# A change to a kernel

A Trainium2 kernel in raw Bass. Each change is traced through the code before it is run; then its result is given, and at the end why.

## The inputs

From the reference program:

~~~python
D_MODEL = 1024
BATCH = 1
SEQ = 128
DEPTH = 2
DEC_BATCH = 1
DEC_SEQ = 256
PAST_LEN = 128
GRID_W = 64
C_CONV = 256
CONV_W = 31
C_FNO = 256
FNO_GROUPS = 4
FNO_GW = C_FNO // FNO_GROUPS
N_HEADS = 8
HEAD_DIM = 64
C_RWKV = N_HEADS * HEAD_DIM
G_RANK = 128
W_RANK = 64
A_RANK = 64
N_DIR = 2
N_BRANCH = 3
D_FF = 2816
N_EXPERTS = 8
TOP_K = 2
D_FF_E = 1408
N_DENSE = (DEPTH + 1) // 2
N_MOE = DEPTH // 2
RMS_EPS = 1e-6
LN_EPS = 1e-5
GN_EPS = 64e-5
OFF_CONV = 0
OFF_FNO = OFF_CONV + 2 * C_CONV
OFF_RWKV = OFF_FNO + C_FNO
N_SHIFT = 3 * C_RWKV + G_RANK + N_DIR * (W_RANK + A_RANK)
OFF_GATE = OFF_RWKV + N_SHIFT
D_IN = OFF_GATE + N_BRANCH * D_MODEL
kernel_name = "hybrid_conv_fnet_rwkv7_diffusion_step"
~~~

The reference program's inputs, by name, type and shape:

~~~text
x_prompt: float32 [1, 128, 1024]
x_sample: float32 [1, 256, 1024]
state_rwkv: float32 [1, 2, 2, 8, 64, 64]
c: float32 [1, 1024]
c_ctx: float32 [1024]
norm1: float32 [2, 1024]
norm2: float32 [2, 1024]
w_ada: float32 [2, 1024, 6144]
b_ada: float32 [2, 6144]
w_in: float32 [2, 1024, 5760]
dw_w: float32 [2, 31, 256]
dw_b: float32 [2, 256]
conv_ln_g: float32 [2, 256]
conv_ln_b: float32 [2, 256]
w_conv_out: float32 [2, 256, 1024]
w_fno_out: float32 [2, 256, 1024]
shift_mu: float32 [2, 1920]
g_up: float32 [2, 128, 512]
dec_w0: float32 [2, 2, 512]
dec_up: float32 [2, 2, 64, 512]
iclr_a0: float32 [2, 2, 512]
iclr_up: float32 [2, 2, 64, 512]
k_k: float32 [2, 512]
k_a: float32 [2, 512]
r_k: float32 [2, 8, 64]
gn_g: float32 [2, 512]
gn_b: float32 [2, 512]
w_rwkv_out: float32 [2, 512, 1024]
w_o: float32 [2, 1024, 1024]
ffn_w_gate: float32 [1, 1024, 2816]
ffn_w_up: float32 [1, 1024, 2816]
ffn_w_down: float32 [1, 2816, 1024]
w_router: float32 [1, 1024, 8]
b_router: float32 [1, 8]
moe_w_gate: float32 [1, 8, 1024, 1408]
moe_w_up: float32 [1, 8, 1024, 1408]
moe_w_down: float32 [1, 8, 1408, 1024]
final_norm: float32 [1024]
~~~

## The kernel

This version passes the check below. Parts that the changes do not touch are left out, as marked.

~~~python
from contextlib import ExitStack
import numpy as np
import concourse.bass as bass
from concourse import mybir
P = 128
DM, DEPTH = 1024, 2
TP, TS = 128, 256
T = TP + TS
SEG = ((0, TP), (TP, T))
KD = DM // P
GRID, CONV_W = 64, 31
CC, CF, CR = 256, 256, 512
HD, NH = 64, 8
# ... lines 14 to 23 left out
NE, DE, KE = 8, 1408, 11
CHUNKS = ((0, 512), (512, 512), (1024, 384))
DOWN = ((0, 4), (4, 4), (8, 3))
GATHER_AT = (29, 32)
E_PIECES = [(which, 2 * k, 2, c0, n) for c0, n in CHUNKS for which in ("moe_w_gate", "moe_w_up") for k in range(KD // 2)]
E_PIECES += [("moe_w_down", k, 1, 0, DM) for k in range(KE - 1)]
# ... lines 30 to 35 stand in the diff
NJOB = 16
DECAY = float(np.exp(-0.5))
F32 = mybir.dt.float32
FILL = 4
F32R = mybir.dt.float32r
I32 = mybir.dt.int32
# ... lines 42 to 45 left out
def tables():
    i = np.arange(P)
    out = {}
    out["ident"] = np.eye(P)
    out["ones"] = np.ones((P, P))
    out["before"] = (i[:, None] < i[None, :]) * 1.0
    out["iota"] = np.tile(np.arange(P), (P, 1))
    out["code"] = np.tile(np.arange(24), (P, 1))
# ... lines 54 to 83 left out
    at, n = {}, 0
    for k, v in tables().items():
        at[k] = (n, v.shape[1])
        n += v.shape[1]
    return at, n
VEC = {
# ... lines 90 to 95 left out
R_CW, R_RK, R_CNT, R_SL, R_FL, R_PS, R_JL, R_TM = 180, 252, 276, 284, 356, 372, 388, 408
# ... lines 97 to 113 left out
def e_transposes(pe, s, transpose, psum, eprod, i, c):
    pe.wait_ge(s("e_prod"), i * 3 + 3 + c + 1)
    if c == 2:
        pe.wait_ge(s("e_pT_rest"), i * 3 + 1)
    k0, kn = DOWN[c]
    for k in range(kn):
        last = transpose(psum[6 + c % 2][:, k * P:(k + 1) * P], eprod[:, (k0 + k) * P:(k0 + k + 1) * P])
    last.then_inc(s("e_pT_full"), 1)
def e_turned(psum, parts_, c):
# ... lines 123 to 130 stand in the diff
def build(nc, dram, outs, marks):
    yp, ys, new_state = outs
    tcol, ncols = table_columns()
    with ExitStack() as ctx:
        TOTAL = 52992 - 80
        base = (nc.sbuf_base + 31) // 32 * 32
        ctx.enter_context(nc.sbuf_tensor("arena", [P, TOTAL], F32))
        psum = [ctx.enter_context(nc.psum_tensor(f"bank{i}", [P, 512], F32)) for i in range(8)]
        used = {}
        def cut(name, start, n):
            used[name] = (start, start + n)
            assert start + n <= TOTAL, (name, start + n)
            return nc.alloc_sbuf_tensor_at(name, [P, n], F32, offset=base + 4 * start, align_bytes=4)[:, :]
        def parts(name, w, k, *starts):
            return [nc.alloc_sbuf_tensor_at(f"{name}_{part}", [P, k * w], F32R, offset=base + 4 * start, align_bytes=4)[:, :]
# ... lines 146 to 160 left out
        hT = cut("hT", o, KD * T).rearrange("p (k t) -> p k t", k=KD); o += KD * T
        low_end = o
        second = cut("second", o, ncols - n_first); o += ncols - n_first
        RING, SLOT = 6, 4 * 256
# ... lines 165 to 176 left out
        BK = cut("BK", o, 2 * NM * T).rearrange("p (k m t) -> p k m t", k=2, m=NM)
# ... lines 178 to 214 left out
        at_ = lambda name: used[name][0]
        merged = [cut(f"merged{k}", at_("Tt") + (4 + k) * T if k < 4 else at_("kk") + (k - 4) * T, T) for k in range(KD)]
        h_parts = {
# ... lines 218 to 220 left out
            "merged": parts("merged", T, KD, at_("z"), at_("z") + KD * T),
            "prod": parts("prod", T, KF, at_("z"), ffn_at),
        }
        assert at_("z") + 2 * KD * T <= used["cvT"][1]
        NSLOT = 3
        w_parts = [parts(f"weights{i}", P, 4, at_("St") + 1024 * i, at_("St") + 1024 * i + 512) for i in range(NSLOT)]
        o = low_end
        htok = cut("htok", o, 3 * DM).rearrange("p (j d) -> p j d", j=3)
        hT_parts = parts("htoken", DM, 3, o, o + 3 * DM); o += 6 * DM
        hG = parts("hG", P, KD, o, o + DM); o += 2 * DM
        eprod = cut("eprod", o, DE); o += DE
        ey = [p_[:, 0, :] for p_ in parts("ey", DM, 1, o, o + DM)]; o += 2 * DM
        eprodT = parts("eprodT", P, KE, o, o + DE); o += 2 * DE
        sel, selT = parts("sel", P, 3, o, o + 3 * P); o += 6 * P
# ... lines 235 to 240 stand in the diff
        brt = cut("brt", o, 8); o += 8
        yacc = cut("yacc", used["hT"][0], 3 * DM).rearrange("p (j d) -> p j d", j=3)
        o = (o + 7) // 8 * 8
        e_raw = [cut(f"e_raw{i}", o + i * DM, DM) for i in range(E_RAW)]; o += E_RAW * DM
        e_w = [[p[:, 0, :] for p in parts(f"e_w{i}", DM, 1, o + 2 * i * DM, o + (2 * i + 1) * DM)] for i in range(E_PARTS)]
        assert o + 2 * E_PARTS * DM <= TOTAL
# ... lines 247 to 249 left out
        ident, ones, heads, before, iota = (tab(k) for k in ("ident", "ones", "heads", "before", "iota"))
# ... lines 251 to 275 left out
        def sem(name):
            if name not in sems:
                sems[name] = Sem(name)
            return sems[name]
        def at(name, *key):
            return sem(name).h, marks.get((name,) + key, 1)
        class Counts:
            def __init__(self, steps):
                self.steps = steps
            def up(self, name, *key, by=1):
                s = sem(name)
                s.n += by
                marks[(name,) + key] = s.n
                if by == 1:
                    self.last = (s.h, s.n)
                return s.h, by
            def step(self):
                return self.up(self.steps)
            def read(self, *job):
                name = f"bank_free{marks.get(('bank',) + job, 0)}"
                self.last = at(name, *job)
                return sem(name).h, 1
            def fill(self, *job):
                return self.up(f"bank_full{marks[('bank',) + job]}", *job)
            def latest(self):
                return self.last
        def bank(*job):
            return psum[marks.get(("bank",) + job, 0)]
        def filled(*job):
            return at(f"bank_full{marks.get(('bank',) + job, 0)}", *job)
        def drained(*job):
            return at(f"bank_free{marks.get(('bank',) + job, 0)}", *job)
# ... lines 308 to 372 left out
        def _(sp):
            S = Counts("sync_step")
            for n, (key, (src, k, w), last) in enumerate(blocks):
                if key[0] == "z" and key[2:] == (0, 0):
                    l = key[1]
                    if l > 0:
                        sp.wait_ge(*filled("gup", l - 1, 3))
                    for i, src_ in enumerate((dram["dec_up"][l].rearrange("d r c -> (d r) c"),
                                              dram["iclr_up"][l].rearrange("d r c -> (d r) c"), dram["g_up"][l])):
                        sp.dma_start(low[:, i, :], src_).then_inc(*S.up("low_in", l, by=16))
                if n >= RING:
                    prev = blocks[n - RING][2]
                    if blocks[n - RING][0] in last_piece:
                        sp.wait_ge(*at("rest_ready", *last_piece[blocks[n - RING][0]]))
                    elif prev[0] == "ada":
                        sp.wait_ge(*at("block_used", *prev))
                    else:
                        sp.wait_ge(*filled(*prev))
                dst = ring[n % RING][:, 0:k * w].rearrange("p (k n) -> p k n", k=k)
                sp.dma_start(dst, src).then_inc(*S.up(f"block_in{n % RING}", *key, by=16))
            sp.wait_ge(*at("h2_ready", 1))
            sp.wait_ge(*filled("o", 1, 7))
            sp.wait_ge(*at("out_stored", "state", 1, 1))
            def expert_weights(e, job):
                for n, (name, k0, kn, c0, w) in enumerate(E_PIECES):
                    if n >= E_RAW and job is None:
                        sp.wait_ge(sem("e_rest").h, n - E_RAW + 1)
                    elif n >= E_RAW:
                        sp.wait_ge(sem("e_rest").h, job * NPC + n - E_RAW + 1)
                    elif job is not None:
# ... lines 403 to 421 stand in the diff
                marks[(f"bank_free{b}",) + job] = uses[b]
                prev_job[b] = job
            def begin(*job, use=None):
                b = jobs[0] % 4 if use is None else use
                jobs[0] += use is None
                marks[("bank",) + job] = b
                if b in prev_job:
                    pe.wait_ge(*at(f"bank_free{b}", *prev_job[b]))
                used_for(b, *job)
                return psum[b]
            def transpose(out, src, n=P):
                return pe.transpose(out, src, ident[0:n, 0:n])
            def mm(out, lhsT, rhs, start, stop):
                return pe.matmul(out, lhsT, rhs, start=start, stop=stop)
# ... lines 436 to 441 left out
            def vectors(l):
# ... lines 443 to 446 left out
                last.then_inc(*E.fill("vec", l))
            vectors(0)
            pe.wait_ge(*at("x_in"))
            for k in range(KD):
# ... lines 451 to 453 left out
                last.then_inc(*E.fill("xt", k))
# ... lines 455 to 457 left out
            def norm_sum(l, which):
# ... lines 459 to 463 left out
                last.then_inc(*E.fill("norm", l, which))
# ... lines 465 to 476 left out
            def dense(job, phase, l, first=False):
# ... lines 478 to 489 left out
                last.then_inc(*E.fill(*job))
# ... lines 491 to 513 left out
            for l in range(DEPTH):
# ... lines 515 to 588 left out
                for d in range(2):
# ... lines 590 to 595 left out
                    for cp in range(NCP):
                        for i in range(3 if d == 0 else 2):
                            b = begin("tok", l, d, cp, i)
                            for m in range(NM):
                                src = (BK[:, i, m, :] if i < 2 else z[:, 8 + m, :])[:, cp * P:(cp + 1) * P]
# ... lines 601 to 711 left out
                    for cp in range(NCP):
# ... lines 713 to 727 left out
                        last.then_inc(*E.fill("Y", l, d, cp))
                    b = begin("sf", l, d)
                    pe.wait_ge(*drained("S", l, d, 1 - d))
                    for m in range(NM):
                        last = transpose(b[0:64, m * P:(m + 1) * P], Sfin[:, m, :])
                    last.then_inc(*E.fill("sf", l, d))
# ... lines 734 to 736 left out
                def gates(pos, src, kn):
                    b_ = BRANCHES[pos]
                    for m in range(KD):
# ... lines 740 to 743 left out
                        tile(b[:, 0:T], lambda k: wb(k, m % 2), lambda k: src[:, k, :], kn).then_inc(*E.fill("br", l, b_, m))
# ... lines 745 to 747 left out
                for m in range(2):
                    pe.wait_ge(*drained("fno2", l, m))
# ... lines 750 to 752 left out
                for cp in range(NCP):
# ... lines 754 to 758 left out
                    last.then_inc(*E.fill("yt", l, cp))
                for m in range(NM):
# ... lines 761 to 763 left out
                    mm(b[:, 0:T], heads, tmp4[1][:, m * T:(m + 1) * T], True, True).then_inc(*E.fill("bon", l, m))
                for m in range(NM):
                    b = begin("gup", l, m)
                    mm(b[:, 0:T], low[:, 2, m * P:(m + 1) * P], z[:, 12, :], True, True).then_inc(*E.fill("gup", l, m))
                for m in range(NM):
                    pe.wait_ge(*drained("gup", l, m))
# ... lines 770 to 775 left out
                if l % 2 == 0:
# ... lines 777 to 781 left out
                    for i in range(KF):
                        pe.wait_ge(*at("prod_rest", l, i))
                        for half in range(2):
                            key = ("fd", l, i, half)
                            pe.wait_ge(*at("rest_ready", *key))
                            for m in range(4):
                                last = three(psum[4 * half + m][:, 0:T], w_parts[piece_at[key] % NSLOT], h_parts["prod"], m, i, i == 0, i == KF - 1)
# ... lines 789 to 810 stand in the diff
                for i in range(j + 1):
                    mm(b[:, j * NE:(j + 1) * NE], before if i == j else ones, ch[:, i * NE:(i + 1) * NE], i == 0, i == j)
# ... lines 813 to 824 stand in the diff
                wr, wl = e_w[n % E_PARTS]
                for k in range(kn):
                    for c0 in range(0, w, 512):
                        cols_ = slice(k * w + c0, k * w + min(w, c0 + 512))
                        out, start, stop = k_out(k0 + k, c0)
                        out = out[:, 0:cols_.stop - cols_.start]
                        mm(out, x[0][:, k0 + k, :], wr[:, cols_], start, False)
                        mm(out, x[1][:, k0 + k, :], wr[:, cols_], False, False)
                        last = mm(out, x[0][:, k0 + k, :], wl[:, cols_], False, stop)
                last.then_inc(s("e_used"), 1)
            def gather(part):
                for k in range(KD):
                    b = psum[2 - 2 * part + k // 4]
# ... lines 838 to 841 left out
            def slots(i):
                for j in range(3):
                    transpose(psum[4][:, j * P:(j + 1) * P], sel[:, j, :].bitcast(F32))
                for j in range(3):
                    last = mm(psum[5][:, 0:1], sel[:, j, :].bitcast(F32), wsel[:, j:j + 1], j == 0, j == 2)
                last.then_inc(s("e_selT_full"), 1)
            def scatter(i, n_):
                j, half = divmod(n_, 2)
                if n_ == 0:
                    pe.wait_ge(s("e_ey"), i * 2 + 2)
                if n_ >= 2:
                    pe.wait_ge(s("e_sc_done"), i * 6 + n_ - 1)
                cols_ = slice(half * 512, (half + 1) * 512)
# ... lines 855 to 864 stand in the diff
                for c in range(3):
                    pe.wait_ge(s("e_prod"), i * 3 + 3 + (1 if c == 2 else 0))
                    if c == 1:
                        slots(i)
                    for n in range(c * CHUNK_PIECES, (c + 1) * CHUNK_PIECES):
                        which = int(E_PIECES[n][0] == "moe_w_up")
                        e_piece(i, n, hG, lambda k, c0: (psum[2 * (c % 2) + which], k == 0, k == KD - 1))
                        if 2 <= n < 8:
                            scatter(i, n - 2)
                    if c > 0:
                        e_transposes(pe, s, transpose, psum, eprod, i, c - 1)
                for n in range(3 * CHUNK_PIECES, NPC):
                    k0 = E_PIECES[n][1]
# ... lines 878 to 885 left out
                    if n == GATHER_AT[0]:
                        pe.wait_ge(s("e_sel"), i + 2)
# ... lines 888 to 895 left out
            for k in range(KD):
# ... lines 897 to 899 left out
                last.then_inc(*E.fill("ey", k))
            norm_sum(DEPTH, 0)
            pe.wait_ge(*at("h_ready", DEPTH))
            for j in range(3):
                for half in range(2):
# ... lines 905 to 907 left out
                    last.then_inc(*E.fill("yo", j, half))
        @block.scalar
        def _(act):
            E = Counts("act_step")
            a = act.activation
            act.dma_start(first, dram["tables"][:, 0:n_first]).then_inc(*E.up("first_in", by=16))
            def rows_in(l):
                for g in (2 * l, 2 * l + 1):
                    r = 0
                    for name, n in VEC["AB"[g % 2]] + (SHARED if g == 0 else ()):
                        src = dram[name] if r >= sum(n_ for _, n_ in VEC["AB"[g % 2]]) else dram[name][l]
                        act.dma_start(rows[r:r + n, g, :], flat(src).rearrange("(r c) -> r c", c=P))\
                            .then_inc(*E.up(f"rows_in{l}", by=16))
                        r += n
            rows_in(0)
            for j in range(3):
                src = dram["x_prompt"][0] if j == 0 else dram["x_sample"][0][(j - 1) * P:j * P, :]
                act.dma_start(xin[:, j, :], src).then_inc(*E.up("x_in", by=16))
            for l in range(1, DEPTH):
                rows_in(l)
            act.dma_start(second, dram["tables"][:, n_first:ncols]).then_inc(*E.up("second_in", by=16))
            def load_state(l):
                sti = st_in.rearrange("p (h k) -> p h k", h=NH)
                for d in range(2):
                    act.dma_start(sti[64 * d:64 * d + 64, :, :], dram["state_rwkv"][0, l, d].rearrange("h v k -> v h k"))\
                        .then_inc(*E.up("st_in", l, by=16))
# ... lines 934 to 972 left out
            def convert(n):
                key, block, raw, _ = pieces[n]
# ... lines 975 to 978 left out
                if n >= NSLOT:
                    prev, _, _, job = pieces[n - NSLOT]
# ... lines 981 to 1009 left out
            for l in range(DEPTH):
# ... lines 1011 to 1021 left out
                for m in range(6):
                    ahead("cf", l, m)
                    act.wait_ge(*filled("cf", l, m))
                    src = bank("cf", l, m)[:, 0:T]
# ... lines 1026 to 1072 left out
                for d in range(2):
# ... lines 1074 to 1077 left out
                    for cp in range(NCP):
                        for i in range(3 if d == 0 else 2):
                            act.wait_ge(*filled("tok", l, d, cp, i))
                            dst = tok[:, i, cp, :] if i < 2 else vtok[:, cp, :]
# ... lines 1082 to 1098 left out
                    for i, step in enumerate(steps(d)):
# ... lines 1100 to 1103 left out
                        a(Wb[i % 2][q, :], bank("W", l, d, i)[q, :], ACT.Copy).then_inc(*E.read("W", l, d, i))
                    if d == 0:
                        for cp in range(NCP):
                            act.wait_ge(*filled("Y", l, d, cp))
                            a(Y[:, cp, :], bank("Y", l, d, cp)[:, :], ACT.Copy).then_inc(*E.read("Y", l, d, cp))
# ... lines 1109 to 1112 left out
                    a(so, bank("sf", l, d)[0:64, :], ACT.Copy).then_inc(*E.read("sf", l, d))
                    act.wait_ge(*E.latest())
                    act.dma_start(new_state[0, l, d].rearrange("h v k -> v h k"), so.rearrange("p (h k) -> p h k", h=NH))\
                        .then_inc(*E.up("out_stored", "state", l, d, by=16))
# ... lines 1117 to 1121 left out
                for i in range(3 * KD):
# ... lines 1123 to 1127 left out
                    elif i >= 8:
                        act.wait_ge(*drained("br", l, BRANCHES[0], m))
                    a(gsig(i), bank("gate", l, b_, m)[:, 0:T], ACT.Sigmoid).then_inc(*E.read("gate", l, b_, m))
                    if i == 0:
                        act.wait_ge(*drained("cln", l, 0))
# ... lines 1133 to 1136 left out
                    if i == 3:
# ... lines 1138 to 1141 left out
                        a(cq[:, 0, :], bank("cln", l, 1)[:, 0:T], ACT.Sqrt, bias=eps[1e-5], scale=1.0 / CC)\
                            .then_inc(*E.read("cln", l, 1))
# ... lines 1144 to 1146 left out
                    if b_ == 2 and m == 1 and l + 1 < DEPTH:
                        for i in range(NM):
                            act.wait_ge(*drained("gup", l, i))
                        ada_copies(l + 1, (0,))
                    if b_ == 2 and m > 0:
                        act.wait_ge(*at("gated", l, 2, m - 1))
                        a(h_parts["merged"][0][:, m - 1, :], merged[m - 1], ACT.Copy).then_inc(*E.up("m_rounded", l, m - 1))
                act.wait_ge(*at("gated", l, 2, KD - 1))
                a(h_parts["merged"][0][:, KD - 1, :], merged[KD - 1], ACT.Copy).then_inc(*E.up("m_rounded", l, KD - 1))
# ... lines 1156 to 1163 left out
                if l % 2 == 0:
                    for m in range(KF + 1):
                        if m < KF:
                            ahead("fg", l, m)
                            act.wait_ge(*filled("fg", l, m))
                            if m >= 3:
                                act.wait_ge(*drained("fu", l, m - 3))
                            a(fsig[m % 3], bank("fg", l, m)[:, 0:T], ACT.Sigmoid).then_inc(*E.up("fsig_ready", l, m))
                            ahead("fu", l, m)
                        if m > 0:
                            act.wait_ge(*drained("fu", l, m - 1))
                            a(h_parts["prod"][0][:, m - 1, :], fprod[(m - 1) % 3], ACT.Copy)\
                                .then_inc(*E.up("prod_rounded", l, m - 1))
# ... lines 1177 to 1193 stand in the diff
                    a(hG[part][:, 4 * h:4 * h + 4, :], psum[2 - 2 * part + h][:, :].rearrange("p (k s) -> p k s", k=4), ACT.Copy)\
# ... lines 1195 to 1216 stand in the diff
                    a(esig[:, 0:n], psum[2 * (c % 2)][:, 0:n], ACT.Sigmoid).then_inc(s("e_sig"), 1)
                    if c == 0:
                        act.wait_ge(s("e_selT_full"), i + 1)
                        a(selT, psum[4][:, 0:3 * P].rearrange("p (j s) -> p j s", j=3), ACT.Copy).then_inc(s("e_selT"), 1)
# ... lines 1221 to 1233 stand in the diff
            squares(DEPTH, 0)
            root(DEPTH, 0)
            for j in range(3):
                for half in range(2):
                    act.wait_ge(*filled("yo", j, half))
                    a(htok[:, j, half * 512:(half + 1) * 512], bank("yo", j, half)[:, :], ACT.Copy)\
                        .then_inc(*E.read("yo", j, half))
                act.wait_ge(*E.latest())
                dst = yp[0] if j == 0 else ys[0][(j - 1) * P:j * P, :]
                act.dma_start(dst, htok[:, j, :]).then_inc(*E.up("out_stored", "y", j, by=16))
        @block.vector
        def _(dve):
            E = Counts("dve_step")
            tt, ts, stt = dve.tensor_tensor, dve.tensor_scalar, dve.scalar_tensor_tensor
            M, A, SUB = ALU.mult, ALU.add, ALU.subtract
# ... lines 1249 to 1253 left out
            def normed(l, which, scale=None):
                dve.wait_ge(*drained("norm", l, which))
                dve.reciprocal(rs, rs).then_inc(*E.step())
                dve.wait_ge(*E.latest())
                dst = hT if scale is None else sq
# ... lines 1259 to 1277 left out
            def residual(job, l, gate, which):
                for m in range(KD):
                    src = bank(*job(m)) if job(m)[0] != "fdown" else psum[m]
# ... lines 1281 to 1288 left out
                    if job(m)[0] == "fdown":
                        if m < 4:
                            ins.then_inc(sem(f"bank_free{m}").h, 1)
                        else:
                            ins.then_inc(*E.up("fdown_done", l))
                    else:
                        ins.then_inc(*E.read(*job(m)))
            def rest(phase, l, g, src):
                dve.wait_ge(*at("x_rounded", phase, l, g))
                xr, xl = (p[:, 2 * g:2 * g + 2, :] for p in h_parts[phase])
                tt(xl, src, xr.bitcast(F32), SUB).then_inc(*E.up("x_parts", phase, l, g))
# ... lines 1300 to 1323 left out
            for l in range(DEPTH):
# ... lines 1325 to 1370 left out
                def taps(n):
                    for i in range(done_taps[0], min(done_taps[0] + n, 2 * CONV_W)):
                        j, m = divmod(i, 2)
                        dst = cvT[:, m, :].rearrange("p (r t) -> p r t", t=GRID)
                        src, w = glu[:, m, :, j:j + GRID], v("dw_w", l, 2 * j + m)
# ... lines 1376 to 1435 left out
                for d in range(2):
# ... lines 1437 to 1440 left out
                    for cp in range(NCP):
                        for hp in range(NH // 2):
                            dve.wait_ge(*filled("pair", l, d, cp, hp))
                            src = bank("pair", l, d, cp, hp)[:, :].rearrange("p (h w) -> p h w", h=2)
# ... lines 1445 to 1454 left out
                    for lev in range(1, LEVELS):
                        for u in range(NCP):
                            dve.wait_ge(*filled("D", l, d, lev, u))
                            src = bank("D", l, d, lev, u)[:, :].rearrange("p (h w) -> p h w", h=NH)
# ... lines 1459 to 1468 left out
                    for i, step in enumerate(steps(d)):
# ... lines 1470 to 1474 left out
                        for c in sorted(step, key=lambda c: nxt(d, c) == "end"):
# ... lines 1476 to 1481 left out
                            for hh in range(2):
                                r = slice(64 * hh, 64 * hh + 64)
                                dst = Sfin[r, :, :] if n == "end" else St[r, n, :, r]
# ... lines 1485 to 1507 left out
                def gated(pos, m):
# ... lines 1509 to 1512 left out
                    dst = merged[m] if pos == 0 else g
# ... lines 1514 to 1529 left out
                dve.wait_ge(*drained('cln', l, 1))
# ... lines 1531 to 1555 left out
                for cp in range(NCP):
# ... lines 1557 to 1562 left out
                    ins.then_inc(*E.read("yt", l, cp))
                for m in range(NM):
                    dve.wait_ge(*filled("bon", l, m))
                    tt(tmp4[2][:, m * T:(m + 1) * T], bank("bon", l, m)[:, 0:T], z[:, 8 + m, :], M).then_inc(*E.read("bon", l, m))
                dve.wait_ge(*E.latest())
                tt(yT, yT, tmp4[2].rearrange("p (m t) -> p m t", m=NM), A).then_inc(*E.step())
                dve.wait_ge(*E.latest())
                for m in range(NM):
                    dve.wait_ge(*filled("gup", l, m))
                    tt(yT[:, m, :], yT[:, m, :], bank("gup", l, m)[:, 0:T], M).then_inc(*E.read("gup", l, m))
# ... lines 1573 to 1581 left out
                if l % 2 == 0:
                    for g in range(4):
                        rest("ffn", l, g, hT[:, 2 * g:2 * g + 2, :])
                    for m in range(KF):
                        dve.wait_ge(*at("fsig_ready", l, m))
                        dve.wait_ge(*filled("fg", l, m))
                        tt(fsig[m % 3], fsig[m % 3], bank("fg", l, m)[:, 0:T], M).then_inc(*E.read("fg", l, m))
                        dve.wait_ge(*E.latest())
                        dve.wait_ge(*filled("fu", l, m))
                        if m >= 3:
                            dve.wait_ge(*at("prod_rest", l, m - 3))
                        tt(fprod[m % 3], fsig[m % 3], bank("fu", l, m)[:, 0:T], M).then_inc(*E.read("fu", l, m))
                        if m > 0:
                            rest_prod(l, m - 1)
# ... lines 1596 to 1603 stand in the diff
            dve.wait_ge(*E.latest())
            for j in range(3):
                dve.max_index(rt[:, R_IX + 8 * j:R_IX + 8 * j + 8].bitcast(U32), rt[:, R_MX + 8 * j:R_MX + 8 * j + 8],
                                     lg[:, 8 * j:8 * j + 8]).then_inc(*E.step())
            mx = rt[:, R_MX:R_MX + 24].rearrange("p (j e) -> p j e", j=3)
            tt(rt[:, R_D:R_D + 3], mx[:, :, 0], mx[:, :, 1], SUB).then_inc(*E.step())
            dve.wait_ge(*E.latest())
            dve.tensor_copy(rt[:, R_IF:R_IF + 24], rt[:, R_IX:R_IX + 24].bitcast(U32)).then_inc(*E.step())
            dve.wait_ge(*E.latest())
            code8 = tab("code")[:, 0:NE]
            for j in range(3):
                for i in range(2):
                    ts(rt[:, R_OH + 24 * i + 8 * j:R_OH + 24 * i + 8 * j + 8], code8,
# ... lines 1617 to 1626 stand in the diff
                o_ = rt[:, R_OH + 8 * j:R_OH + 8 * j + 8]
                ts(o_, o_, rt[:, R_P + j:R_P + j + 1], None, M).then_inc(*E.step())
            dve.wait_ge(*E.latest())
            for j in range(3):
                for t in range(3):
                    stt(rt[:, R_CW + 24 * j + 8 * t:R_CW + 24 * j + 8 * t + 8],
                               rt[:, R_OH + 24 + 8 * j:R_OH + 24 + 8 * j + 8], rt[:, R_P + 3 + j:R_P + 4 + j],
                               rt[:, R_OH + 8 * j:R_OH + 8 * j + 8], M, A).then_inc(*E.step())
            dve.wait_ge(*filled("rank"))
            rk = rt[:, R_RK:R_RK + 24]
            stt(rk, bank("rank")[:, 0:24], 1.0, rt[:, 0:24], A, M).then_inc(*E.step())
            cnt = rt[:, R_CNT:R_CNT + 8]
            dve.tensor_copy(cnt, bank("rank")[:, 24:32]).then_inc(*E.read("rank"))
            dve.wait_ge(*E.latest())
            for j in range(3):
# ... lines 1642 to 1647 stand in the diff
            dve.wait_ge(*E.latest())
            dve.tensor_tensor_scan(rt[:, R_PS:R_PS + 16], ones[:, 0:16], fl, 0.0, M, A).then_inc(*E.step())
            dve.wait_ge(*E.latest())
            tt(rt[:, R_PS:R_PS + 16], rt[:, R_PS:R_PS + 16], fl, M).then_inc(*E.step())
            jl = rt[:, R_JL:R_JL + 17]
            dve.wait_ge(*E.latest())
            dve.tensor_reduce(jl[:, 0:1], rt[:, R_PS:R_PS + 16], AX.X, ALU.max).then_inc(*E.step())
            dve.wait_ge(*E.latest())
            ts(jl[:, 0:1], jl[:, 0:1], float(NE), None, A).then_inc(*E.step())
            dve.tensor_copy(jl[:, 1:9], code8).then_inc(*E.step())
            for q in range(8):
                o_ = rt[:, R_TM + 16 * q:R_TM + 16 * q + 16]
                stt(o_, rt[:, R_PS:R_PS + 16], float(q + 1), tab("code")[:, 8:24], ALU.is_equal, M).then_inc(*E.step())
            dve.wait_ge(*E.latest())
            dve.tensor_reduce(jl[:, 9:17], rt[:, R_TM:R_TM + 128].rearrange("p (q i) -> p q i", q=8), AX.X, A).then_inc(*E.step())
            dve.wait_ge(*E.latest())
            t1 = rt[:, R_TM:R_TM + 17]
            ts(t1, jl, float(NE), -float(NE), ALU.is_ge, M).then_inc(*E.step())
            ts(rt[:, R_TM + 32:R_TM + 49], jl, float(2 * NE), -float(NE), ALU.is_ge, M).then_inc(*E.step())
            dve.wait_ge(*E.latest())
            tt(t1, t1, rt[:, R_TM + 32:R_TM + 49], A).then_inc(*E.step())
            dve.wait_ge(*E.latest())
            tt(t1, t1, jl, A).then_inc(*E.step())
            dve.wait_ge(*E.latest())
# ... lines 1672 to 1692 stand in the diff
                dst = yacc[:, j, half * 512:(half + 1) * 512]
                tt(dst, dst, psum[6 + half][:, :], A).then_inc(s("e_sc_done"), 1)
            def output_rest(i):
                for half in range(2):
# ... lines 1697 to 1721 stand in the diff
                    dve.wait_ge(s("e_silu"), i * 3 + c + 1)
                    tt(eprod[:, c0:c0 + n], esig[:, 0:n], psum[2 * (c % 2) + 1][:, 0:n], M).then_inc(s("e_prod"), 1)
                    if c > 0:
# ... lines 1725 to 1734 stand in the diff
            dve.tensor_copy(stat[:, 84:85], ident[:, 0:1]).then_inc(*E.up("yacc_ready"))
            residual(lambda m: ("ey", m), 1, 40, 2)
            normed(DEPTH, 0, lambda k: v("final_norm", 0, k))
        @block.gpsimd
        def _(pool):
            E = Counts("pool_step")
            def rests(*kinds):
                for n in phase_pieces(*kinds):
                    key, _, raw, _ = pieces[n]
# ... lines 1744 to 1746 left out
            for l in range(DEPTH):
                rests(("z", l), ("cf", l))
                pool.wait_ge(*filled("cf", l, 5))
                pool.memset(St, 0.0).then_inc(*E.up("St_zero", l))
                for d in range(2):
                    pool.wait_ge(*filled("pair", l, d, NCP - 1, NH // 2 - 1))
                    for u in range(NCP):
                        pool.tensor_copy(Tt[:, u, :, :], tab("eye64").rearrange("p (a w) -> p a w", a=1).broadcast_to([P, NH, C]))\
                            .then_inc(*E.up("Tt_eye", l, d, u))
# ... lines 1756 to 1761 stand in the diff
        "ffn_w_gate", "ffn_w_up", "ffn_w_down", "w_router", "b_router",
        "moe_w_gate", "moe_w_up", "moe_w_down", "final_norm"]
_OUTS = [(1, TP, DM), (1, TS, DM), (1, DEPTH, 2, NH, HD, HD)]
def kernel(**inputs):
    import concourse.bacc as bacc
    from concourse.bass_utils import run_bass_kernel_spmd as run
# ... lines 1768 to 1770 left out
    for _ in range(2):
        nc = bacc.Bacc("TRN2", target_bir_lowering=False, num_devices=1)
        dram = {n: nc.dram_tensor(f"in_{n}", a.shape, F32, kind="ExternalInput").ap() for n, a in arrays.items()}
        outs = [nc.dram_tensor(f"out_{i}", s, F32, kind="ExternalOutput").ap() for i, s in enumerate(_OUTS)]
        build(nc, dram, outs, marks)
    r = run(nc, [{f"in_{n}": a for n, a in arrays.items()}], core_ids=[0])
    return tuple(r.results[0][f"out_{i}"] for i in range(len(_OUTS)))
~~~

## The check

Each version is built for the chip and then run in the instruction-level simulator with its race detector on. The run must end, and the outputs must be finite and agree with the reference within bounds. A version can fail by a data race, a semaphore race, a deadlock, NaN or inf, wrong values, a read of memory that it has not written, or a refusal by the build. The simulator fills memory that was never written with NaN and refuses most reads of bytes that still belong to an earlier tile.

## Change 1, to the kernel above

~~~diff
--- before.py
+++ after.py
@@ -30,6 +30,7 @@
 E_PIECES += [("moe_w_down", KE - 1, 1, h * DM // 2, DM // 2) for h in range(2)]
 NPC = len(E_PIECES)
 E_RAW, E_PARTS = NPC // 2, 4
+E_AHEAD = E_PARTS - 1
 assert NPC % E_RAW == 0 and NPC % E_PARTS == 0
 CHUNK_PIECES = KD
 NCODE = 3 * NE
@@ -123,8 +124,10 @@
     k0, kn = DOWN[c]
     src = psum[6 + c % 2][:, 0:kn * P].rearrange("p (k s) -> p k s", k=kn)
     return (src,) + tuple(p[:, k0:k0 + kn, :] for p in parts_)
+def e_landed(n):
+    return f"e_first{n}" if n < E_AHEAD else f"e_in{n % E_RAW}"
 def e_rest(eng, s, e_raw, e_w, i, n):
-    _, _, kn, _, w = E_PIECES[n]
+    _, _, kn, _, w = E_PIECES[n % NPC]
     eng.wait_ge(s("e_rounded"), i * NPC + n + 1)
     wr, wl = (p[:, 0:kn * w] for p in e_w[n % E_PARTS])
     eng.tensor_tensor(wl, e_raw[n % E_RAW][:, 0:kn * w], wr.bitcast(F32), ALU.subtract).then_inc(s("e_rest"), 1)
@@ -235,6 +238,7 @@
         wsel = cut("wsel", o, 3); o += 3
         wslot = cut("wslot", o, 1); o += 1
         esig = cut("esig", o, 512); o += 512
+        lgT = cut("lgT", used["esig"][0], T)
         rt = cut("rt", o, 900); o += 900
         rt_i = rt[:, 560:600].bitcast(I32)
         wrt = cut("wrt", o, 64).rearrange("p (k e) -> p k e", k=KD); o += 64
@@ -403,19 +407,21 @@
                         sp.wait_ge(sem("e_rest").h, (job - 1) * NPC + n - E_RAW + NPC + 1)
                     src = dram[name][0, e].rearrange("(k p) n -> p k n", p=P)[:, k0:k0 + kn, c0:c0 + w]
                     dst = e_raw[n % E_RAW][:, 0:kn * w].rearrange("p (k n) -> p k n", k=kn)
-                    sp.dma_start(dst, src).then_inc(sem(f"e_in{n % E_RAW}").h, 16)
+                    sp.dma_start(dst, src).then_inc(sem(e_landed(n)).h, 16)
             expert_weights(0, None)
             sp.wait_ge(*at("jobs_ready"))
             jobs = sp.value_load(rt_i[0:1, 0:1], min_val=NE, max_val=NJOB)
             with sp.Fori(1, jobs) as j:
                 e = sp.value_load(rt_i[0:1, bass.ds(j + 1, 1)], min_val=0, max_val=NE - 1)
                 expert_weights(e, j)
+            for n in range(E_AHEAD):
+                sp.sem_inc(sem(e_landed(n)).h, 16)
             sp.wait_ge(sem("out_stored").h, 16 * 7)
         @block.tensor
         def _(pe):
             E = Counts("pe_step")
             jobs = [0]
-            uses = [0] * 4
+            uses = [0] * 8
             prev_job = {}
             def used_for(b, *job):
                 uses[b] += 1
@@ -789,22 +795,30 @@
                             last.then_inc(*E.up("piece_used", *key))
                     for m in range(4):
                         used_for(m, "fdown", l, m)
-            b = begin("logit")
+            b = begin("logit", use=6)
             pe.wait_ge(*at("h2_ready", DEPTH - 1))
             pe.wait_ge(*at("h_odd", DEPTH - 1, 1, 3))
             pe.wait_ge(*at("router_in"))
+            for k in range(KD):
+                last = mm(b[0:NE, 0:T], wrt[:, k, :], hT[:, k, :], k == 0, k == KD - 1)
+            last.then_inc(*E.fill("logit"))
+            def turn_tokens(ks):
+                for k in ks:
+                    b = begin("htok", k, use=None if k < 4 else k)
+                    for i in range(4):
+                        j, kk_ = divmod(4 * k + i, KD)
+                        last = transpose(b[:, i * P:(i + 1) * P], hT[:, kk_, j * P:(j + 1) * P])
+                    last.then_inc(*E.fill("htok", k))
+            def warm(n):
+                for _ in range(n * FILL):
+                    mm(psum[7][:, 0:P], ident, ident, True, True)
+            turn_tokens(range(1))
+            b = begin("logit_turned", use=6)
             for j in range(3):
-                for k in range(KD):
-                    mm(b[:, j * NE:(j + 1) * NE], hT[:, k, j * P:(j + 1) * P], wrt[:, k, :], k == 0, False)
-                last = mm(b[:, j * NE:(j + 1) * NE], ones[0:1, :], brt[0:1, :], False, True)
-            last.then_inc(*E.fill("logit"))
-            for k in range(6):
-                b = begin("htok", k)
-                for i in range(4):
-                    j, kk_ = divmod(4 * k + i, KD)
-                    last = transpose(b[:, i * P:(i + 1) * P], hT[:, kk_, j * P:(j + 1) * P])
-                last.then_inc(*E.fill("htok", k))
-            b = begin("rank")
+                last = pe.transpose(b[:, j * NE:(j + 1) * NE], lgT[0:NE, j * P:(j + 1) * P], ident[0:NE, 0:NE])
+            last.then_inc(*E.fill("logit_turned"))
+            turn_tokens(range(1, 3))
+            b = begin("rank", use=6)
             pe.wait_ge(*at("chosen_ready"))
             ch = rt[:, 0:24]
             for j in range(3):
@@ -813,12 +827,13 @@
             for i in range(3):
                 last = mm(b[:, 24:32], ones, ch[:, i * NE:(i + 1) * NE], i == 0, i == 2)
             last.then_inc(*E.fill("rank"))
-            pe.wait_ge(*at("jobs_ready"))
+            turn_tokens(range(3, 6))
             for m in range(4):
                 pe.wait_ge(*at(f"bank_free{m}", *prev_job[m]))
             pe.wait_ge(*at("fdown_done", 0))
             s = lambda name: sem(name).h
             pe.sem_inc(s("e_used"), E_PARTS)
+            warm(2)
             def e_piece(i, n, x, k_out):
                 _, k0, kn, _, w = E_PIECES[n]
                 pe.wait_ge(s("e_rest"), i * NPC + n + 1)
@@ -855,10 +870,13 @@
                 mm(psum[6 + half][:, :], selT[:, j, :], ey[0][:, cols_], True, False)
                 mm(psum[6 + half][:, :], selT[:, j, :], ey[1][:, cols_], False, True).then_inc(s("e_sc"), 1)
             for k in range(6):
-                pe.wait_ge(*drained("htok", k))
+                pe.wait_ge(*at("htok_rounded", k))
             pe.wait_ge(s("e_sel"), 1)
             gather(0)
+            for k in range(6):
+                pe.wait_ge(*drained("htok", k))
             gather(1)
+            pe.wait_ge(*at("jobs_ready"))
             njobs = pe.value_load(rt_i[0:1, 0:1], min_val=NE, max_val=NJOB)
             with pe.Fori(0, njobs) as i:
                 pe.wait_ge(s("e_hG"), i * 4 + 4)
@@ -1177,17 +1195,31 @@
                     for n in phase_pieces(("fd", l)):
                         convert(n)
             act.dma_start(wrt, dram["w_router"][0].rearrange("(k p) e -> p k e", p=P)).then_inc(*E.up("router_in", by=16))
-            act.dma_start(brt[0:1, :], dram["b_router"]).then_inc(*E.up("router_in", by=16))
+            act.dma_start(brt[0:NE, 0:1], dram["b_router"].rearrange("o e -> e o")).then_inc(*E.up("router_in", by=16))
+            def round_tokens(ks):
+                for k in ks:
+                    act.wait_ge(*filled("htok", k))
+                    flatk = hT_parts[0].rearrange("p j d -> p (j d)")[:, k * 512:(k + 1) * 512]
+                    a(flatk, bank("htok", k)[:, :], ACT.Copy).then_inc(*E.up("htok_rounded", k))
+            round_tokens(range(3))
             act.wait_ge(*at("chosen_ready"))
             for i in range(2):
                 a(rt[:, R_P + 3 * i:R_P + 3 * i + 3], rt[:, R_D:R_D + 3], ACT.Sigmoid, scale=1.0 if i == 0 else -1.0)\
                     .then_inc(*E.up("weights_ready", i))
-            for k in range(6):
-                act.wait_ge(*filled("htok", k))
-                flatk = hT_parts[0].rearrange("p j d -> p (j d)")[:, k * 512:(k + 1) * 512]
-                a(flatk, bank("htok", k)[:, :], ACT.Copy).then_inc(*E.up("htok_rounded", k))
+            round_tokens(range(3, 6))
             s = lambda name: sem(name).h
-            act.wait_ge(*at("jobs_ready"))
+            def e_round(i, n0, n1):
+                for n in range(n0, n1):
+                    _, _, kn, _, w = E_PIECES[n % NPC]
+                    act.wait_ge(s("e_used"), i * NPC + n + 1)
+                    if n % NPC < E_AHEAD:
+                        act.wait_ge(s(e_landed(n % NPC)), i * 16 + 16 * (n // NPC + 1))
+                    elif n % E_RAW < E_AHEAD:
+                        act.wait_ge(s(e_landed(n)), i * 16 + 16)
+                    else:
+                        act.wait_ge(s(e_landed(n)), i * (16 * NPC // E_RAW) + 16 * (n // E_RAW + 1))
+                    a(e_w[n % E_PARTS][0][:, 0:kn * w], e_raw[n % E_RAW][:, 0:kn * w], ACT.Copy).then_inc(s("e_rounded"), 1)
+            e_round(0, 0, E_AHEAD)
             def e_gathered(i, part):
                 for h in range(2):
                     act.wait_ge(s("e_gather"), i * 4 + 2 * part + h + 1)
@@ -1195,22 +1227,16 @@
                         .then_inc(s("e_hG"), 1)
             e_gathered(0, 0)
             e_gathered(0, 1)
+            act.wait_ge(*at("jobs_ready"))
             njobs = act.value_load(rt_i[0:1, 0:1], min_val=NE, max_val=NJOB)
             with act.Fori(0, njobs) as i:
-                def e_round(n0, n1):
-                    for n in range(n0, n1):
-                        _, _, kn, _, w = E_PIECES[n]
-                        act.wait_ge(s("e_used"), i * NPC + n + 1)
-                        act.wait_ge(s(f"e_in{n % E_RAW}"), i * (16 * NPC // E_RAW) + 16 * (n // E_RAW + 1))
-                        a(e_w[n % E_PARTS][0][:, 0:kn * w], e_raw[n % E_RAW][:, 0:kn * w], ACT.Copy).then_inc(s("e_rounded"), 1)
                 def e_turn(c):
                     act.wait_ge(s("e_pT_full"), i * 3 + c + 1)
                     src, dst, _ = e_turned(psum, eprodT, c)
                     a(dst, src, ACT.Copy).then_inc(s("e_pT"), 1)
-                e_round(0, E_PARTS)
-                done = E_PARTS
+                done = E_AHEAD
                 for c, (c0, n) in enumerate(CHUNKS):
-                    e_round(done, CHUNK_PIECES * (c + 1) + E_PARTS - 1)
+                    e_round(i, done, CHUNK_PIECES * (c + 1) + E_PARTS - 1)
                     done = CHUNK_PIECES * (c + 1) + E_PARTS - 1
                     act.wait_ge(s("e_used"), i * NPC + E_PARTS + CHUNK_PIECES * (c + 1))
                     act.wait_ge(s("e_prod"), i * 3 + 3 + c)
@@ -1221,13 +1247,13 @@
                         a(wslot, psum[5][:, 0:1], ACT.Copy).then_inc(s("e_selT"), 1)
                     else:
                         e_turn(c - 1)
-                e_round(done, done + 4)
+                e_round(i, done, done + 4)
                 e_turn(2)
-                e_round(done + 4, GATHER_AT[0] + E_PARTS)
+                e_round(i, done + 4, GATHER_AT[0] + E_PARTS)
                 e_gathered(i + 1, 0)
-                e_round(GATHER_AT[0] + E_PARTS, GATHER_AT[1] + 3)
+                e_round(i, GATHER_AT[0] + E_PARTS, GATHER_AT[1] + E_PARTS)
                 e_gathered(i + 1, 1)
-                e_round(GATHER_AT[1] + 3, NPC)
+                e_round(i, GATHER_AT[1] + E_PARTS, NPC + E_AHEAD)
                 act.wait_ge(s("e_used"), i * NPC + E_PARTS + NPC)
                 for half in range(2):
                     a(ey[0][:, half * 512:(half + 1) * 512], psum[4 + half][:, :], ACT.Copy, scale=wslot).then_inc(s("e_eyr"), 1)
@@ -1596,8 +1622,10 @@
                     rest_prod(l, KF - 1)
                     residual(lambda m: ("fdown", l, m), l, 40, 2)
             dve.wait_ge(*filled("logit"))
+            ts(lgT[0:NE, :], bank("logit")[0:NE, 0:T], brt[0:NE, 0:1], None, A).then_inc(*E.read("logit"))
+            dve.wait_ge(*filled("logit_turned"))
             lg = rt[:, R_LG:R_LG + 24]
-            dve.tensor_copy(lg, bank("logit")[:, 0:24]).then_inc(*E.read("logit"))
+            dve.tensor_copy(lg, bank("logit_turned")[:, 0:24]).then_inc(*E.read("logit_turned"))
             dve.wait_ge(*E.latest())
             for j in range(3):
                 dve.max(rt[:, R_MX + 8 * j:R_MX + 8 * j + 8], lg[:, 8 * j:8 * j + 8]).then_inc(*E.step())
@@ -1617,10 +1645,6 @@
                               rt[:, R_IF + 8 * j + i:R_IF + 8 * j + i + 1], None, ALU.is_equal).then_inc(*E.step())
             dve.wait_ge(*E.latest())
             tt(rt[:, 0:24], rt[:, R_OH:R_OH + 24], rt[:, R_OH + 24:R_OH + 48], A).then_inc(*E.up("chosen_ready"))
-            for k in range(6):
-                dve.wait_ge(*at("htok_rounded", k))
-                hi, lo = (p_.rearrange("p j d -> p (j d)")[:, k * 512:(k + 1) * 512] for p_ in hT_parts)
-                tt(lo, bank("htok", k)[:, :], hi.bitcast(F32), SUB).then_inc(*E.read("htok", k))
             for i in range(2):
                 dve.wait_ge(*at("weights_ready", i))
             for j in range(3):
@@ -1642,6 +1666,19 @@
                 for t in range(3):
                     ts(rt[:, R_SL + 24 * j + 8 * t:R_SL + 24 * j + 8 * t + 8], rk[:, 8 * j:8 * j + 8],
                               -1.0 - P * t, None, A).then_inc(*E.step())
+            s = lambda name: sem(name).h
+            def select(code):
+                for j in range(3):
+                    ts(sel[:, j, :], iota, rt[:, code(R_SL + 24 * j)], None, ALU.is_equal)
+                for j in range(3):
+                    ins = dve.tensor_copy(wsel[:, j:j + 1], rt[:, code(R_CW + 24 * j)])
+                return ins
+            dve.wait_ge(*E.latest())
+            select(lambda at_: slice(at_, at_ + 1)).then_inc(s("e_sel"), 1)
+            for k in range(6):
+                dve.wait_ge(*at("htok_rounded", k))
+                hi, lo = (p_.rearrange("p j d -> p (j d)")[:, k * 512:(k + 1) * 512] for p_ in hT_parts)
+                tt(lo, bank("htok", k)[:, :], hi.bitcast(F32), SUB).then_inc(*E.read("htok", k))
             fl = rt[:, R_FL:R_FL + 16]
             for t in range(2):
                 ts(fl[:, 8 * t:8 * t + 8], cnt, float(P * (t + 1)), None, ALU.is_gt).then_inc(*E.step())
@@ -1672,21 +1709,12 @@
             dve.tensor_copy(rt_i[:, 1:17], t1[:, 1:17]).then_inc(*E.step())
             dve.tensor_copy(rt_i[:, 0:1], jl[:, 0:1]).then_inc(*E.step())
             dve.tensor_copy(rt_i[:, 17:34], jl).then_inc(*E.up("jobs_ready"))
-            s = lambda name: sem(name).h
-            dve.memset(yacc, 0.0).then_inc(*E.step())
-            for zero in (ey[0], ey[1], selT):
-                dve.memset(zero.bitcast(F32), 0.0).then_inc(*E.step())
-            dve.memset(wslot, 0.0).then_inc(*E.step())
-            dve.wait_ge(*E.latest())
+            dve.wait_ge(*at("zeroed", "yacc"))
+            dve.wait_ge(*at("zeroed", "wslot"))
+            dve.wait_ge(*at("jobs_ready"))
             dve.sem_inc(s("e_prod"), 3)
             dve.sem_inc(s("e_eyr"), 2)
             njobs = dve.value_load(rt_i[0:1, 0:1], min_val=NE, max_val=NJOB)
-            def select(code):
-                for j in range(3):
-                    ts(sel[:, j, :], iota, rt[:, bass.ds(code + (R_SL + 24 * j), 1)], None, ALU.is_equal)
-                for j in range(3):
-                    ins = dve.tensor_copy(wsel[:, j:j + 1], rt[:, bass.ds(code + (R_CW + 24 * j), 1)])
-                return ins
             def add_output(i, n_):
                 j, half = divmod(n_, 2)
                 dve.wait_ge(s("e_sc"), i * 6 + n_ + 1)
@@ -1697,25 +1725,24 @@
                     dve.wait_ge(s("e_eyr"), i * 2 + half + 1)
                     cols_ = slice(half * 512, (half + 1) * 512)
                     stt(ey[1][:, cols_], psum[4 + half][:, :], wslot, ey[0][:, cols_].bitcast(F32), M, SUB).then_inc(s("e_ey"), 1)
-            select(dve.value_load(rt_i[0:1, 18:19], min_val=0, max_val=NCODE - 1)).then_inc(s("e_sel"), 1)
+            def e_rests(i, n0, n1):
+                for n in range(n0, n1):
+                    e_rest(dve, s, e_raw, e_w, i, n)
+            e_rests(0, 0, E_AHEAD)
             with dve.Fori(0, njobs) as i:
-                def e_rests(n0, n1):
-                    for n in range(n0, n1):
-                        e_rest(dve, s, e_raw, e_w, i, n)
                 def e_turn_rest(c):
                     dve.wait_ge(s("e_pT"), i * 3 + c + 1)
                     src, rounded_, dst = e_turned(psum, eprodT, c)
                     tt(dst, src, rounded_.bitcast(F32), SUB).then_inc(s("e_pT_rest"), 1)
-                done = E_PARTS - 1
-                e_rests(0, done)
+                done = E_AHEAD
                 output_rest(i)
                 for c, (c0, n) in enumerate(CHUNKS):
                     if c == 0:
                         for n_ in range(6):
-                            e_rests(done, 5 + n_)
+                            e_rests(i, done, 5 + n_)
                             done = 5 + n_
                             add_output(i, n_)
-                    e_rests(done, CHUNK_PIECES * (c + 1) + E_PARTS - 1)
+                    e_rests(i, done, CHUNK_PIECES * (c + 1) + E_PARTS - 1)
                     done = CHUNK_PIECES * (c + 1) + E_PARTS - 1
                     dve.wait_ge(s("e_sig"), i * 3 + c + 1)
                     tt(esig[:, 0:n], esig[:, 0:n], psum[2 * (c % 2)][:, 0:n], M).then_inc(s("e_silu"), 1)
@@ -1725,10 +1752,11 @@
                         e_turn_rest(c - 1)
                     if c == 1:
                         dve.wait_ge(s("e_selT_full"), i + 1)
-                        select(dve.value_load(rt_i[0:1, bass.ds(i + 19, 1)], min_val=0, max_val=NCODE - 1)).then_inc(s("e_sel"), 1)
-                e_rests(done, done + 4)
+                        code = dve.value_load(rt_i[0:1, bass.ds(i + 19, 1)], min_val=0, max_val=NCODE - 1)
+                        select(lambda at_: bass.ds(code + at_, 1)).then_inc(s("e_sel"), 1)
+                e_rests(i, done, done + 4)
                 e_turn_rest(2)
-                e_rests(done + 4, NPC)
+                e_rests(i, done + 4, NPC + E_AHEAD)
             output_rest(njobs)
             for n_ in range(6):
                 add_output(njobs, n_)
@@ -1756,6 +1784,13 @@
                 rests(("gate", l), ("o", l))
                 if l % 2 == 0:
                     rests(("fg", l), ("fu", l), ("fd", l))
+            pool.wait_ge(*filled("o", DEPTH - 1, KD - 1))
+            for zero in (ey[0], ey[1], selT):
+                pool.memset(zero.bitcast(F32), 0.0).then_inc(*E.step())
+            pool.memset(wslot, 0.0).then_inc(*E.up("zeroed", "wslot"))
+            for k in range(6):
+                pool.wait_ge(*filled("htok", k))
+            pool.memset(yacc, 0.0).then_inc(*E.up("zeroed", "yacc"))
 _INS = ["x_prompt", "x_sample", "state_rwkv", "c", "c_ctx", "norm1", "norm2", "w_ada", "b_ada", "w_in",
         "dw_w", "dw_b", "conv_ln_g", "conv_ln_b", "w_conv_out", "w_fno_out", "shift_mu", "g_up",
         "dec_w0", "dec_up", "iclr_a0", "iclr_up", "k_k", "k_a", "r_k", "gn_g", "gn_b", "w_rwkv_out", "w_o",
~~~

### Trace

1. Hunks in order.
 - `E_AHEAD` = 3 and `e_landed`: pieces 0..2 of a job land on `e_first0..2`, the rest on `e_in{n % 18}`. `e_rest` indexes with `n % NPC`.
 - `lgT` is [P, 384] over `esig`.
 - SP: a closing `sem_inc` of 16 on each `e_first`. `uses` has 8 entries.
 - PE: the logit matmul turns round, in bank 6; `logit_turned` and `rank` also use bank 6; htok 4 and 5 use banks 4 and 5; `warm` writes bank 7; gathers and `jobs_ready` move.
 - ACT: bias load as [8,1], `round_tokens`, `e_round(0, 0, 3)` before the loop, three pieces ahead inside it.
 - DVE: bias add into `lgT`, first `select` with static code 0, low parts of the tokens later, zeroing removed, rests ahead.
 - Pool: zeroes `ey`, `selT`, `wslot`, `yacc`.

2. Constants. Three chunks times 2 times 4 give 24 pieces, plus 10, plus 2: NPC = 36, E_RAW = 18, E_PARTS = 4. Both asserts hold.

3. Do the landing counts match?
 - Piece 0 before the loop waits `e_first0` >= 16. In trip i, n = 36 waits i*16 + 32, which is the load of job i+1.
 - Piece 18 takes the `elif`: `e_in0` >= i*16 + 16, one load per job on that semaphore.
 - Piece 3 waits i*32 + 16 on `e_in3` and piece 21 waits i*32 + 32, two loads per job.
 - In the last trip n = 36 needs njobs*16 + 16; the SP `sem_inc` supplies the last 16. The counts agree.

4. Can that `sem_inc` meet the wait meant for the last job's DMA? SP issues piece 20 of a looped job only after `e_rest` >= job*36 + 3, so pieces 0..2 of that job have been rounded, hence landed and waited for. The `sem_inc` comes after piece 35. Likewise job 1's load on `e_first0` waits `e_rest` >= 19. Increments on each `e_first` are separated by their waits. No semaphore race.

5. What does the surplus round read in the last trip? 36 % 18 = 0, so `e_raw[0..2]` hold pieces 18..20 of the last job, landed and already read by ACT. Widths come from `E_PIECES[n % NPC]`: pieces 0..2 are 2*512 = 1024 wide, as are 18..20 if taken whole (c0 = 1024 chunk: 2*384 = 768). Columns 768..1023 then keep the older piece 0..2 of that job, so every byte is written. The result is never multiplied.

6. Slots in `e_w`. PE first gives `e_used` 4. ACT's piece n waits i*36 + n + 1, so piece n-4 has been consumed. n = 38 needs i*36 + 39; PE reaches i*36 + 40 at the end of the job. Total order of `e_rounded` and `e_rest` stays 0, 1, 2, ... across the loop edge: 3 before, 36 per trip.

7. Does ACT's larger range block a gather? Before `e_gathered(i+1, 1)` it rounds up to n = 35, which needs 32 pieces used, 0..31. PE gathers at n == 32, at a place in left-out lines, but pieces 0..31 are used whichever side of piece 32 the gather stands. The first gather has the same form: n = 32 needs 0..28 used with the gather at 29. No cycle.

8. The start-up chain. PE fills `logit`; DVE adds the bias and frees bank 6; PE's `begin("logit_turned", use=6)` waits for that very increment, which also covers `lgT`. Then htok 1, 2; DVE reaches `chosen_ready`; PE fills `rank`; ACT has htok 0..2, gives `weights_ready`; DVE reads `rank`; PE turns htok 3..5; ACT rounds; DVE selects, then frees the htok banks; PE passes the four `bank_free` waits and increments `e_used`; ACT's `e_round(0, 0, 3)` starts. DVE needs `e_round` only after `jobs_ready`. No cycle.

9. Shapes. `mm(b[0:NE, 0:T], wrt[:, k, :], hT[:, k, :])` is [128,8] against [128,384], 384 columns in one bank. The transpose of [8,128] with `ident[0:8,0:8]` gives [128,8]. The bias is [8,1] per partition; its DMA is covered by `router_in`, which PE waits for before `logit`. `lgT` needs 384 of the 512 columns of `esig`, whose own use begins inside the expert loop.

10. PSUM banks.
 - Banks 4 to 7 were read by DVE in the dense residual of layer 0; `h2_ready` of layer 1 follows that, and htok and logit come after it.
 - `rank` in bank 6 is read by DVE before `e_sel`, which PE awaits before the loop writes bank 6.
 - `gather(0)` writes 2 and 3, `gather(1)` writes 0 and 1, after the four frees. Token parts: high by `htok_rounded`, low by `drained("htok", k)`.
 - `warm` writes bank 7 after `fdown_done`, and only PE touches it next.
 - Four rotating jobs replace eight, so the rotation modulo 4 is unchanged.

11. The first `output_rest(0)` multiplies banks 4 and 5 by `wslot` = 0. htok 4 and 5 fill all 512 columns with finite values, so the product is 0. DVE waits `zeroed` before its `sem_inc` on `e_eyr`, and PE reads `selT` and `ey` only after `e_ey`. `wslot`'s increment stands behind the earlier Pool memsets; the Trainium skill states that GpSimd is strict FIFO per Q7 core and that an instruction completes when all eight have finished, so every core has passed them.

12. Static `select`. Before, index 18 held `jl[1]` = `code8[0]` = 0; now column `R_SL + 24j` is taken directly, the same column. `dve.wait_ge(*E.latest())` stands after the R_SL steps and counts the R_CW steps on the same semaphore. Later trips still use i + 19.

13. Pool over live data? `yacc` lies on `hT`. Its PE readers, logits and turns, are finished once all six `filled("htok", k)` hold. `ey`, `selT` and `wslot` are zeroed after `filled("o", 1, 7)`, earlier than `h2_ready(1)`. Is a buffer of the second norm, such as `sq`, or `so` under an outgoing DMA, at those addresses? Those cuts are in left-out lines, so this stays undecided. The printed resident `merged` parts have no reader after the last `o` matmul.

14. Weighing. Every count, bank and handover that is printed closes. The riskiest new access is Pool's early zeroing: its consumers are closed by `dve.wait_ge(*at("zeroed", "wslot"))`, while its earlier residents are guarded by `pool.wait_ge(*filled("o", DEPTH - 1, KD - 1))` alone. The surplus round is closed by SP's final `sem_inc`. The forecast is a pass, with a data race at that Pool memset as the chief alternative.

Verdict before the run: it passes the check (chance of passing: 77 in 100).

### Result

The version passed the check. It also gave the right result on a Trainium2 chip.

## Why change 1 passed

A near version failed with a data race:

~~~text
RaceCondition: Single-core race (core 0)
READ(rt_160) without proper synchronization with prior op WRITE(rt_160) which is DVE instruction #1053, but this READ is only synchronized with DVE instructions through #1051.
Prior Instruction I-16690 : DVE TensorCopy out=[dt.int32@rt_160_set+560:[[900, 128], [1, 1]]] in=[dt.float32@rt_160_set+388:[[900, 128], [1, 1]]]  update:S[dve_step]++1
Current Instruction I-16697 : DVE TensorLoad out=[R[DVE_tmp_load_rt_160_16696]] in=[dt.int32@rt_160_set+560:[[900, 1], [1, 1]]] 
~~~

From that version to this one:

~~~diff
--- before.py
+++ after.py
@@ -1712,4 +1712,5 @@
             dve.wait_ge(*at("zeroed", "yacc"))
             dve.wait_ge(*at("zeroed", "wslot"))
+            dve.wait_ge(*at("jobs_ready"))
             dve.sem_inc(s("e_prod"), 3)
             dve.sem_inc(s("e_eyr"), 2)
~~~

The easiest place to break was DVE's own `njobs = dve.value_load(rt_i[0:1, 0:1], ...)`. DVE writes that word itself, in `dve.tensor_copy(rt_i[:, 0:1], jl[:, 0:1])`.

Before change 1, the memsets and the `dve.wait_ge(*E.latest())` after them stood between copy and load, and that wait on `dve_step` covered the copy. Change 1 moves the zeroing to Pool and removes that wait. The two `zeroed` waits order DVE behind Pool, not behind DVE's own copies.

The added `dve.wait_ge(*at("jobs_ready"))` restores the order. `jobs_ready` is incremented by `dve.tensor_copy(rt_i[:, 17:34], jl)`, issued just after the copy of word 0, on an engine that the Trainium skill calls strict FIFO.

The near version differs only by this line, and its message names the pair. I-16690, DVE #1053, copies column 388 (`R_JL`) to column 560, the start of `rt_i`. I-16697 loads column 560 into a register while synchronized only through #1051.

The rule, that program order on one engine does not cover a read after a write, comes from the message; the skill's warning that DRAIN does not make such a read safe agrees for DVE operands. It does not measure a register load. The near version on a chip: not run.

The trace in hindsight. The pass was reached without testing the deciding place. Step 11 cites the `zeroed` waits and passes over the `jobs_ready` wait beside them; no step asks what orders `value_load` after the copy into `rt_i`. Steps 3 to 8 soundly closed the counts and start-up order.

Step 5 is false in "1024 wide, as are 18..20 if taken whole": pieces 18..20 are 2*384 = 768 wide.

Step 14 says more than the trace had tested in "Every count, bank and handover that is printed closes": this printed handover does close, by the `jobs_ready` wait, but no step tested it.

Step 13 left the earlier residents under Pool's zeroing open, on left-out lines. The pass shows no race there in the simulator, and the chip run gave the right result without proving the order. Step 10 also leans on left-out lines for banks 4 to 7 in layer 1.

To carry over. When work moves off an engine and its trailing `wait_ge(*E.latest())` goes with it, list at least every later read on that engine that the wait covered, register loads by `value_load` included, and find the wait or explicit drain that now covers each.
